# A change to a kernel

A Trainium2 kernel in raw Bass. Each change is traced through the code before it is run; then its result is given, and at the end why.

## The inputs

From the reference program:

~~~python
D_MODEL = 1024
BATCH = 1
SEQ = 512
DEPTH = 2
D_MIX = D_MODEL
HG_HEADS = 4
HG_DK = 128
HG_DV = 128
HG_W = HG_HEADS * HG_DV
HG_CHUNK = 64
NSA_HEADS = 8
NSA_KV_HEADS = 2
NSA_DH = 64
NSA_G = NSA_HEADS // NSA_KV_HEADS
NSA_W = NSA_HEADS * NSA_DH
KV_W = NSA_KV_HEADS * NSA_DH
CMP_BLOCK = 32
CMP_STRIDE = 16
CMP_HIDDEN = 128
SLC_BLOCK = 64
SLC_TOPK = 16
SLC_Q_BLOCK = 64
WINDOW = 512
Q_BLOCK = 128
FORCE_SCORE = 1e4
ROPE_THETA = 500000.0
ROPE_DIM = NSA_DH // 4
PLE_DIM = 256
RMS_EPS = 1e-6
IN_SPLITS = (HG_W,) * 5 + (NSA_W,) + (KV_W,) * 6 + (3 * NSA_HEADS, NSA_W)
IN_COLS = 5 * HG_W + NSA_W + 6 * KV_W + 3 * NSA_HEADS + NSA_W
MEM_LEN = 256
CONV_WIDTH = 256
CONV_K = 3
RET_HEADS = 4
RET_QK_DIM = 64
RET_V_DIM = 128
RET_CHUNK = 128
RET_QK = RET_HEADS * RET_QK_DIM
RET_V = RET_HEADS * RET_V_DIM
ROPE_BASE = 10000.0
SG_GROUPS = 4
SG_GROUP_DIM = 64
SG_WIDTH = SG_GROUPS * SG_GROUP_DIM
SG_CHUNK = 128
N_BRANCH = 3
XA_HEADS = 4
XA_HEAD_DIM = D_MODEL // XA_HEADS
def setup_inputs(seed=0):
    out = dict(first_inputs(seed))
    for name, value in second_inputs(seed + 1).items():
        if name != "x":
            out[name + "_2"] = value
    return out
def setup_inputs(seed=0):
    import zlib
    import numpy as np
    out = dict(_drawn_inputs(seed))
    spreads = {}
    factors = {'hgrn_onorm_g': 3.812,
     'nsa_qnorm_g': 8.0,
     'nsa_knorm_g': 8.0,
     'cmp_pe': 4.693,
     'ple_norm_g': 4.327,
     'ret_gn_2': 7.25,
     'sg_ln_2': 8.0,
     'norm_xa_2': 8.0,
     'norm_mem_2': 8.0,
     'norm_ffn_2': 2.951,
     'final_norm_2': 2.854}
    for name, (base, spread) in spreads.items():
        noise = np.random.default_rng([zlib.crc32(name.encode()), seed]).standard_normal(out[name].shape)
        drawn = base * np.exp(spread * noise) if base else spread * noise
        out[name] = __import__('jax').numpy.asarray(drawn.astype(out[name].dtype))
    for name, factor in factors.items():
        out[name] = (out[name] * factor).astype(out[name].dtype)
    return out
~~~

## The kernel

This version passes the check below. Parts that the changes do not touch are left out, as marked.

~~~python
from contextlib import ExitStack
import numpy as np
import concourse.bass as bass
from concourse import mybir
F32 = mybir.dt.float32
F32R = mybir.dt.float32r
BF16 = mybir.dt.bfloat16
U8 = mybir.dt.uint8
ALU = mybir.AluOpType
ACT = mybir.ActivationFunctionType
AX = mybir.AxisListType.X
P = 128
DEPTH = 2
D = 1024
T = 512
TT = T // P
KD = D // P
# ... lines 18 to 20 left out
HG = 4
LEVELS = 7
KV_LEVEL = LEVELS - 2
NH, NKV, DH = 8, 2, 64
NG = NH // NKV
NCMP = (T - 32) // 16 + 1
GROUP = (slice(0, DH), slice(DH, 2 * DH))
# ... lines 28 to 47 left out
    one = {}
# ... lines 49 to 55 left out
    two = {}
# ... lines 57 to 75 left out
def tm_chunks(w, c0, cols, tiles=KD, step=2, k0=0):
    return [(w, k, min(step, k0 + tiles - k), c0, cols) for k in range(k0, k0 + tiles, step)]
class Signal:
    def __init__(self, sem, before, per):
        self.sem, self.before, self.per = sem, before, per
        self.made = self.seen = 0
    def up(self):
        self.made += 1
        return self.sem, 1
    def at(self, l, n):
        return self.sem, l * self.per + (self.before + n)
    def next(self, l):
        self.seen += 1
        return self.at(l, self.seen)
    def last(self, l):
        return self.at(l, self.made)
class Groups:
    def __init__(self, steps, groups_of, banks, filled, emptied):
        self.place, used, turn = {}, [0] * 8, {}
        for step in steps:
# ... lines 96 to 102 left out
    def ps(self, name):
        return self.banks[self.place[name][0]]
# ... lines 105 to 107 left out
    def full(self, name):
        return self.f[self.place[name][0]].up()
# ... lines 110 to 112 left out
    def empty(self, name):
        return self.e[self.place[name][0]].up()
    def evacuated(self, name, l):
        b, n = self.place[name]
        return self.e[b].at(l, n + 1)
# ... lines 118 to 121 left out
    for i, step in enumerate(main[first:]):
# ... lines 123 to 132 left out
HEADS = [TT // (qt + 1) for qt in range(TT)]
UNITS = [(qt, g, br) for qt in range(TT) for g in range(NKV) for br in range(2)]
ROWS = [(u, i) for u, (qt, _, _) in enumerate(UNITS) for i in range(NG // HEADS[qt])]
TURNS = [(u, kt) for u, (qt, _, _) in enumerate(UNITS) for kt in range(qt + 1)]
P_ROWS, TURN_SLOTS, TURN_LEAD = 10, 3, 2
def rows_of(u):
    return [j for j, (v, _) in enumerate(ROWS) if v == u]
def attention_steps():
    out, t, j, scored, shared, compressed = [], 0, 0, [], [], []
    def product(t):
        u, kt = TURNS[t]
        qt, g, br = UNITS[u]
# ... lines 145 to 151 stand in the diff
            compressed = compressed_steps(0)
        slot = []
        u, kt = TURNS[t]
        qt, g, br = UNITS[u]
        turned = all(i in weighed for i in rows_of(u))
        if turned:
            slot += [("turn", t)]
            t += 1
            if qt and kt == 0 and (g, br) == (0, 0):
                compressed = compressed_steps(qt)
        slot += [("exp", i) for i in scored]
        weigh, shared, scored = shared, scored, []
# ... lines 164 to 183 left out
def place(steps, at, more, ahead=False):
    i = steps.index(at) + (not ahead)
    steps[i:i] = more
def steps_one():
# ... lines 188 to 213 left out
    main, last = attention_steps()
    main.insert(1, ("c_key",))
    for gate, before in ((("nz_exp", 2), ("exp", 1)), (("nz_exp", 3), ("exp", 2)), (("nz_gate", 2), ("weigh", 1)), (("nz_gate", 3), ("weigh", 2))):
# ... lines 217 to 233 left out
    for i, (step, after) in enumerate(zip(steps, steps[1:])):
# ... lines 235 to 343 left out
    up = [x for f in range(FT) for x in (("fm", "u", f, ("w1_2", 0, KD, f * P, P)), ("fm", "w", f, ("w3_2", 0, KD, f * P, P)))]
# ... lines 345 to 386 left out
        hh, qt = step[1:]
# ... lines 388 to 393 left out
def build(nc, d, out, counts):
    made = []
    with ExitStack() as ctx:
# ... lines 397 to 405 left out
        xlo = sb("xlo", [P, KD, T], F32R)
        ident = sb("ident", [P, P])
        eps = sb("eps", [P, 1])
        ones = sb("ones", [P, 1])
        mix_gains = sb("mix_gains", [P, 2 * DEPTH + 1, KD])
        ple_gains = sb("ple_gains", [P, DEPTH, KD])
        all_gains2 = sb("all_gains2", [P, DEPTH, 3, KD])
        gmix = sb("gmix", [P, KD])
        gple = sb("gple", [P, KD])
        zero = sb("zero", [P, 1])
        ss = sb("ss", [P, TT])
        rstd = sb("rstd", [P, TT])
# ... lines 418 to 423 stand in the diff
        tA, tB, tC, tD = (sb(f"t{c}", [P, T]) for c in "ABCD")
        diag = tD[:, :].rearrange("p (t q) -> p t q", t=TT)
        row = tD
        assert nc.sbuf_base == turned_at + TURN_SLOTS * 2 * T * 4
        Pt = nc.alloc_sbuf_tensor_at("Pt", [P, TURN_SLOTS, 2, T], F32R, offset=turned_at)
        banks = [ctx.enter_context(nc.psum_tensor(f"bank{b}", [P, 512], F32)) for b in range(8)]
        one = ExitStack()
        k1 = {n: sb("k1_" + n, [P, w], where=one) for n, w in d["w1"].items() if n not in ("ident", "causal")}
# ... lines 432 to 448 left out
        decays_at = nc.sbuf_base
        decays = sb("decays", [P, 4, T], where=one)
        eB, kdx, qdec, kdec = (decays[:, i, :] for i in range(4))
# ... lines 452 to 462 left out
        gts = sb("gts", [P, TT, 3, NH], where=one)
# ... lines 464 to 469 left out
        rsc = sb("rsc", [32, 2], where=one)
        mx = sb("mx", [P, NH], where=one)
        nm = sb("nm", [P, 4, HEADS[0]], where=one)
        sums = sb("sums", [P, 8, NG], where=one)
        coef = sb("coef", [P, 8, NG], where=one)
        sumc = sb("sumc", [P, NH], where=one)
        qTn = qT
# ... lines 477 to 487 stand in the diff
        y = (qdec, kdec)
        with ExitStack() as early:
            bT = sb("bT", [P, HG, T], where=early)
            paired_at = nc.sbuf_base
            kT = sb("kT", [P, HG, T], where=early)
            ghg = sb("ghg", [P, TT, T], where=early)
            v = sb("v", [P, TT, T], where=early)
            q = sb("q", [P, TT, NG, NKV, DH], where=early)
        kk2 = nc.alloc_sbuf_tensor_at("kk2", [P, TT, 2, NKV, 2 * DH], F32, offset=paired_at)
# ... lines 497 to 516 left out
        two = ExitStack()
# ... lines 518 to 568 left out
        def signal(name, credit=0):
            s = sem(name)
            per = [counts.get((name, st), 0) for st in (1, 2)]
            pair = [Signal(s, credit, per[0]), Signal(s, credit + DEPTH * per[0], per[1])]
            for st, one_ in enumerate(pair):
                made.append((name, st + 1, one_))
            return pair
# ... lines 576 to 596 left out
        class Ring:
# ... lines 598 to 610 left out
            def hi(self, l, j):
# ... lines 612 to 624 left out
        ss_done = signal("ss_done")
        rs_done = signal("rs_done")
        mem_diag = signal("mem_diag")[1]
        rep_ready = signal("rep_ready")
        fg_b, fg_c, fg_d, fg_k, fg_t = (signal(f"forget_{c}")[0] for c in "bcdkt")
        b_ready = signal("b_ready")[0]
        go_ready, z_gated = signal("go_ready")[0], signal("z_gated")[0]
        d_ready, e_ready, qk_ready = signal("d_ready")[0], signal("e_ready")[0], signal("qk_ready")[0]
        prep_exp, prep_done = signal("prep_exp")[0], signal("prep_done")[0]
# ... lines 634 to 640 stand in the diff
        sg_ready, rot_ready, qx_ready, yb_ready, sgw_ready = (signal(n)[1] for n in ("sg_ready", "rot_ready", "qx_ready", "yb_ready", "sgw_ready"))
        xq_ready = signal("xq_ready")[1]
        ya_ready, g_ready, px_ready = (signal(n)[1] for n in ("ya_ready", "g_ready", "px_ready"))
        mg_ready = [signal(n)[1] for n in ("mg_low_ready", "mg_high_ready")]
        p_loaded = sem("p_loaded")
        mem_loaded = sem("mem_loaded")
# ... lines 647 to 650 left out
        def tensor_one(pe, l):
# ... lines 652 to 655 left out
            def turn(name, tiles, src, m=P):
# ... lines 657 to 659 left out
                mm.then_inc(*G.full(name))
            def product(step, names, rows, k_of):
                _, kind, i, n, (_, k0, nk, _, cols) = step
                s = chunk(step)
                for tt in range(TT):
# ... lines 665 to 675 left out
                    if i == n - 1:
                        mm.then_inc(*G.full(names[tt]))
            def product_turned(step, names):
                _, kind, i, n, (_, k0, nk, _, cols) = step
                s = chunk(step)
                for m in range(NG):
# ... lines 682 to 692 left out
                    if i == n - 1:
                        mm.then_inc(*G.full(names[m]))
# ... lines 695 to 796 left out
            def kv_product(hh):
# ... lines 798 to 806 left out
                mm.then_inc(*G.full(name))
            def step_hg_out(step):
# ... lines 809 to 819 left out
                mm.then_inc(*G.full(name))
# ... lines 821 to 839 left out
            def step_c_in(step):
                w = step[1]
                if w == 0:
# ... lines 843 to 845 left out
                    pe.transpose(G.ps(("pe",))[:, 0:P], pe_raw[:, :], ident[:, :]).then_inc(*G.full(("pe",)))
                for g in range(NKV):
                    turn(("ct", w, g), TT, lambda tt: kvc[:, tt, 2 * w + g].rearrange("p a d -> p (a d)"))
            def step_c_hid(step):
# ... lines 850 to 861 left out
                if i == 1:
                    mm.then_inc(*G.full(name))
            def step_c_back(step):
# ... lines 865 to 871 left out
                mm.then_inc(*G.full(name))
            def step_c_out(step):
                for w in range(2):
                    pe.wait_ge(*G.evacuated(("cb", w), l))
                pe.wait_ge(*G.free(("co",), l))
                for w in range(2):
                    for g in range(NKV):
                        mm = pe.matmul(G.ps(("co",))[0:NCMP, (2 * w + g) * DH:(2 * w + g + 1) * DH],
                                       hid[:, w, g * NCMP:(g + 1) * NCMP], w2[:, w, :], start=True, stop=True)
                mm.then_inc(*G.full(("co",)))
            def step_c_key(step):
                pe.wait_ge(*kc_ready.next(l))
                pe.wait_ge(*G.free(("ck",), l))
                pe.transpose(G.ps(("ck",))[:, 0:P], kcn.rearrange("p g d -> p (g d)"), ident[:, :]).then_inc(*G.full(("ck",)))
            def step_c_score(step):
                qt = step[1]
                name = ("cs", qt)
                if qt == 0:
                    pe.wait_ge(*G.evacuated(("ck",), l))
                pe.wait_ge(*G.free(name, l))
                for m in range(NG):
                    mm = pe.matmul(G.ps(name)[:, m * P:(m + 1) * P], qTn[:, m, qt * P:(qt + 1) * P], kcT, start=True, stop=True)
# ... lines 894 to 912 stand in the diff
                (qt, g, br), name = UNITS[u], ("s", j)
                n, heads = (qt + 1) * P, HEADS[qt]
                if j == 0:
                    pe.wait_ge(*G.evacuated(("qr", NG - 1), l))
                pe.wait_ge(*G.free(name, l))
                for w in range(heads):
                    a = qhl[:, g * NG + i * heads + w, qt * P:(qt + 1) * P]
                    pe.matmul(G.ps(name)[:, w * n:(w + 1) * n], a, khh[:, g, br, 0:n], start=(w == 0), stop=False)
                    pe.matmul(G.ps(name)[:, w * n:(w + 1) * n], a, kll[:, g, br, 0:n], start=False, stop=False)
                diagonal = G.ps(name)[:, 0:heads * n].rearrange("p (w k) -> p w k", w=heads)[:, :, qt * P:n]
                pe.matmul(diagonal, identb[:, :], causal[:, :].unsqueeze(1).to_broadcast([P, heads, P]), start=False, stop=True)\
                    .then_inc(*G.full(name))
            def step_turn(step):
# ... lines 926 to 928 left out
                if kt == 0:
                    pe.wait_ge(*pn_ready.at(l, rows_of(u)[-1] + 1))
# ... lines 931 to 933 left out
                mm.then_inc(*G.full(name))
            def step_value(step):
                t = step[1]
                u, kt = TURNS[t]
                qt, g, br = UNITS[u]
# ... lines 939 to 946 left out
                pe.matmul(G.ps(name)[:, :], vhi[:, kt, br, :], Pt[:, slot, 1, :], start=False, stop=False).then_inc(*v_done.up())
# ... lines 948 to 956 left out
        def scalar_one(act, l):
# ... lines 958 to 962 left out
            sigs = dict(act_step=act_step[0], hi=hi_done[0], ex=exp_done[0], sq=sq_done[0], ss=ss_done[0], rs=rs_done[0])
            def link(ins):
                ins.then_inc(*sigs["act_step"].up())
                act.wait_ge(*sigs["act_step"].last(l))
            def one_over(x):
                act.wait_ge(*sigs["act_step"].last(l))
                link(nc.scalar.activation(x, x, ACT.Ln, bias=1.0))
                return nc.scalar.activation(x, x, ACT.Exp, scale=-1.0)
            def gate(name, cols=T, src=None, scale=-1.0):
# ... lines 972 to 983 left out
                nc.scalar.activation(et[:, i, 0:cols], src, ACT.Exp, scale=scale).then_inc(*sigs["act_step"].up())
                one_over(et[:, i, 0:cols]).then_inc(*sigs["ex"].up())
            def square_place():
                i = n_sq[0]
                n_sq[0] += 1
                act.wait_ge(*(sigs["ss"].at(l, i - 1) if i >= 2 else fg_t.at(l, HG)))
                return sq[:, i % 2, :]
            def root(dst, src, count, cols, sums_made):
                if sums_made:
                    act.wait_ge(*sigs["ss"].at(l, sums_made))
                if sigs["rs"].made:
                    act.wait_ge(*sigs["rs"].last(l))
                rows = src.shape[0]
                link(nc.scalar.activation(lnv[0:rows, 0:cols], src, ACT.Ln, scale=1.0 / count, bias=eps[0:rows, :]))
                nc.scalar.activation(dst, lnv[0:rows, 0:cols], ACT.Exp, scale=-0.5).then_inc(*sigs["rs"].up())
            def scaled(dst, name, by):
                act.wait_ge(*G.filled(name, l))
                nc.scalar.activation(dst, G.ps(name)[:, :], ACT.Identity, scale=by).then_inc(*G.empty(name))
            def copy_group(dst, name, src=None):
                act.wait_ge(*G.filled(name, l))
                nc.scalar.copy(dst, G.ps(name)[:, :] if src is None else src).then_inc(*G.empty(name))
            def hi(dst, name, src=None):
                act.wait_ge(*G.filled(name, l))
                nc.scalar.copy(dst, G.ps(name)[:, :] if src is None else src).then_inc(*sigs["hi"].up())
            sums_made = [0]
            def step_sums(step):
                which = step[1]
                for tt in range(TT):
# ... lines 1012 to 1015 left out
                    ins = nc.scalar.activation(sq[:, :, :].rearrange("p a t -> p (a t)"), h[:, tt, :], ACT.Square, accum_out=ss[:, tt:tt + 1])
# ... lines 1017 to 1054 left out
            def step_tm(step):
# ... lines 1056 to 1058 left out
                for tt in range(TT):
# ... lines 1060 to 1075 left out
                    elif kind == "nq":
# ... lines 1077 to 1081 left out
                        nc.scalar.activation(place, G.ps(name)[:, :], ACT.Square, scale=r).then_inc(*G.empty(name))
                        sums_made[0] += 1
                    elif kind == "kc":
# ... lines 1085 to 1087 left out
                        nc.scalar.activation(kvc[:, tt, :, 1, :], src, ACT.Identity, scale=r).then_inc(*G.empty(name))
                    elif kind in ("ks", "kw"):
                        br = 0 if kind == "ks" else 1
                        act.wait_ge(*G.filled(name, l))
                        nc.scalar.activation(kk[:, tt, br, :], G.ps(name)[:, 0:P], ACT.Identity, scale=r)
                        ins = nc.scalar.activation(vv[:, tt, br, :], G.ps(name)[:, P:2 * P], ACT.Identity, scale=r)
                        if br:
                            ins = nc.scalar.activation(gts[:, tt].rearrange("p b h -> p (b h)"), G.ps(name)[:, 2 * P:2 * P + 24],
                                                       ACT.Exp, scale=minus_r)
                        ins.then_inc(*G.empty(name))
# ... lines 1098 to 1123 left out
            def step_hg_out(step):
# ... lines 1125 to 1127 left out
                nc.scalar.activation(place, G.ps(name)[:, :], ACT.Square).then_inc(*sigs["sq"].up())
# ... lines 1129 to 1140 left out
            def step_q_rope(step):
                for n in range(NG):
                    act.wait_ge(*G.filled(("qr", n), l))
                    for g, part in enumerate(GROUP):
                        nc.scalar.copy(qhl[part, g * NG + n, :], G.ps(("qr", n))[part, :]).then_inc(*sigs["hi"].up())
# ... lines 1146 to 1149 left out
            def step_k_pair(step):
                act.wait_ge(*k_ready.next(l))
                for x in range(2):
                    ins = nc.scalar.copy(kk2[:, :, :, :, x * DH:(x + 1) * DH].rearrange("p t b g d -> p (t b g) d"),
                                         kk[:, :, :, :].rearrange("p t b (g d) -> p (t b g) d", g=NKV))
                ins.then_inc(*k_paired.up())
# ... lines 1156 to 1160 left out
            def step_c_in(step):
                w = step[1]
                if w == 0:
                    copy_group(peT[:, :, :].rearrange("p w j -> p (w j)"), ("pe",), G.ps(("pe",))[:, 0:32])
                act.wait_ge(*G.evacuated(("ct", w, 1), l))
                nc.scalar.copy((chl0, chl1)[w][:, :, 0, :], cin.rearrange("p j g c -> p j (g c)")).then_inc(*sigs["hi"].up())
            def step_c_hid(step):
                if step[2] == 1:
# ... lines 1169 to 1180 stand in the diff
            def step_c_key(step):
                act.wait_ge(*G.filled(("ck",), l))
                nc.scalar.copy(kcT[0:DH, 0:NCMP], G.ps(("ck",))[0:DH, 0:NCMP])
                nc.scalar.copy(kcT[DH:P, DH:DH + NCMP], G.ps(("ck",))[DH:P, 0:NCMP]).then_inc(*G.empty(("ck",)))
# ... lines 1185 to 1196 stand in the diff
                qt = UNITS[u][0]
                name, n, heads = ("s", j), (qt + 1) * P, HEADS[qt]
                if j == 8:
                    act.wait_ge(*vs_ready.at(l, 2))
                if j >= P_ROWS:
                    before = ROWS[j - P_ROWS][0]
                    act.wait_ge(*G.filled(("t", TURNS.index((before, UNITS[before][0]))), l))
                act.wait_ge(*nm_ready[0].next(l))
                for w in range(heads):
                    at = slice(w * n, (w + 1) * n)
                    ins = nc.scalar.activation(p_row(j)[:, at], G.ps(name)[:, at], ACT.Exp, bias=nm[:, j % 4, w:w + 1],
                                               accum_out=sums[:, u % 8, i * heads + w:i * heads + w + 1])
                ins.then_inc(*G.empty(name))
            def step_turn(step):
# ... lines 1211 to 1213 left out
                hi(Pt[:, t % TURN_SLOTS, 0, :], ("t", t))
            def step_y_part(step):
                qt, g = step[1:]
                if g == NKV - 1:
                    act.wait_ge(*G.evacuated(("o_a", qt, g), l))
                    nc.scalar.copy(xhi[:, HG:KD, qt * P:(qt + 1) * P], y[qt % 2].rearrange("p (n q) -> p n q", n=NG)).then_inc(*sigs["hi"].up())
            table = {"sums": step_sums, "z_exp": step_gate, "nz_exp": step_gate,
                     "turn_low": step_turn_low, "turn_high": step_turn_high, "fm": step_fm,
# ... lines 1222 to 1228 stand in the diff
                    high_part(act, l, chunks1, ring1, number1[step] + HIGH_LEAD)
                if step[0] in table:
                    table[step[0]](step)
        def vector_one(dve, l):
            G = G1
            tt_, ts, stt = nc.vector.tensor_tensor, nc.vector.tensor_scalar, nc.vector.scalar_tensor_tensor
            step_sig, hi_s, ex, sq_s, ss_s, rs = dve_step[0], hi_done[0], exp_done[0], sq_done[0], ss_done[0], rs_done[0]
            n_et, n_sq = [0], [0]
            def link(ins):
                ins.then_inc(*step_sig.up())
                dve.wait_ge(*step_sig.last(l))
# ... lines 1240 to 1244 left out
            def lo(dst, name, part, src=None, gain=None):
                dve.wait_ge(*hi_s.next(l))
                ps = G.ps(name)[:, :] if src is None else src
                if gain is None:
                    tt_(dst, ps, part.bitcast(F32), ALU.subtract).then_inc(*G.empty(name))
                else:
                    stt(dst, ps, gain, part.bitcast(F32), ALU.mult, ALU.subtract).then_inc(*G.empty(name))
# ... lines 1252 to 1264 left out
            def step_sums(step):
                dve.wait_ge(*rs.next(l))
                if step[1] == "mix":
                    nc.vector.tensor_copy(diag, rstd[:, :].unsqueeze(2).to_broadcast([P, TT, P])).then_inc(*rep_ready[0].up())
                    link(tt_(squared[:, :], rstd[:, :], rstd[:, :], ALU.mult))
            def step_rows(step):
                name = ("rows", step[1])
                dve.wait_ge(*G.filled(name, l))
                nc.vector.tensor_copy(row[:, :], G.ps(name)[:, :]).then_inc(*G.empty(name))
                dve.wait_ge(*G.evacuated(name, l))
            def step_fm(step):
# ... lines 1276 to 1279 left out
                tt_(fx[step[2]], G.ps(name)[:, :], row[:, :], ALU.mult).then_inc(*G.empty(name))
            def step_forget_early(step):
# ... lines 1282 to 1287 left out
                tt_(c, a, x, ALU.subtract).then_inc(*fg_k.up())
                ts(t, a, c1, lowest, ALU.add, ALU.max)
                link(ts(a, a, c1a, None, ALU.add))
                stt(a, a, -1.0, a, ALU.mult, ALU.min).then_inc(*fg_c.up())
            def step_forget_late(step):
# ... lines 1293 to 1297 left out
                for c in range(TT):
                    at = slice(c * P, (c + 1) * P)
                    ins = nc.vector.tensor_tensor_scan(bT[:, hh, at], ones[:, :].to_broadcast([P, P]), t[:, at], 0.0, ALU.mult, ALU.add)
                ins.then_inc(*b_ready.up())
            def step_tm(step):
# ... lines 1303 to 1305 left out
                for tt in range(TT):
                    name = (kind, tt)
                    ps = G.ps(name)[:, :] if name in G.place else None
                    if kind == "nq":
# ... lines 1310 to 1312 left out
                        nc.vector.tensor_reduce(ssq[:, tt, :].rearrange("p (n g) -> p g n", g=NKV),
                                                place.rearrange("p (g n d) -> p g n d", g=NKV, n=NG), AX, ALU.add).then_inc(*ss_s.up())
                    elif kind == "nz":
                        dve.wait_ge(*G.filled(name, l))
                        tt_(nzs[:, tt, :], ps, row[:, :], ALU.mult).then_inc(*G.empty(name))
# ... lines 1318 to 1424 left out
            def step_q_norm(step):
# ... lines 1426 to 1429 left out
                tt_(q3, q3, qg[:, :].unsqueeze(1).to_broadcast([P, TT * NH, DH]), ALU.mult).then_inc(*q_ready.up())
            def step_q_rot(step):
                dve.wait_ge(*G.evacuated(("qn", NG - 1), l))
# ... lines 1433 to 1443 left out
            def step_q_rope(step):
                for n in range(NG):
                    for g, part in enumerate(GROUP):
                        dve.wait_ge(*hi_s.next(l))
                        ins = tt_(qhl[GROUP[1 - g], g * NG + n, :], G.ps(("qr", n))[part, :], qhl[part, g * NG + n, :].bitcast(F32), ALU.subtract)
                    ins.then_inc(*G.empty(("qr", n)))
# ... lines 1450 to 1469 left out
            def step_c_in(step):
# ... lines 1471 to 1474 left out
                for g in range(NKV):
                    name = ("ct", w, g)
                    dve.wait_ge(*G.filled(name, l))
                    for a in range(2):
                        rows = slice(a * DH, (a + 1) * DH)
                        tok = G.ps(name)[rows, :].rearrange("p (c j a) -> p a j c", j=8, a=2)[:, a]
                        for b in range(2):
                            pe8 = peT[rows, w, 8 * b:8 * b + 8].unsqueeze(2).to_broadcast([DH, 8, NCMP])
                            ins = tt_(cin[rows, 8 * b:8 * b + 8, g, :], tok[:, :, b:b + NCMP], pe8, ALU.add)
                    ins.then_inc(*G.empty(name))
                dve.wait_ge(*hi_s.next(l))
                x = (chl0, chl1)[w]
                tt_(x[:, :, 1, :], cin.rearrange("p j g c -> p j (g c)"), x[:, :, 0, :].bitcast(F32), ALU.subtract).then_inc(*clo_ready.up())
            def step_c_back(step):
                name = ("cb", step[1])
                e = et_place()[:, 0:2 * NCMP]
                tt_(hid[:, step[1], :], e, G.ps(name)[:, 0:2 * NCMP], ALU.mult).then_inc(*G.empty(name))
            def step_c_out(step):
                place = sq[0:NCMP, n_sq[0] % 2, 0:P]
                n_sq[0] += 1
                dve.wait_ge(*sq_s.next(l))
# ... lines 1496 to 1504 stand in the diff
                name = ("cs", qt)
                dve.wait_ge(*G.filled(name, l))
                ps = G.ps(name)[:, :].rearrange("p (n g c) -> p g n c", n=NG, g=NKV)
                for g in range(NKV):
                    ins = tt_(cs[:, g * NG:(g + 1) * NG, :], ps[:, g, :, 0:NCMP], bias.to_broadcast([P, NG, NCMP]), ALU.add)
                ins.then_inc(*G.empty(name))
                dve.wait_ge(*G.evacuated(name, l))
                link(nc.vector.tensor_reduce(mx[:, :], cs, AX, ALU.max))
                tt_(cs, cs, mx[:, :].unsqueeze(2).to_broadcast([P, NH, NCMP]), ALU.subtract).then_inc(*cs_ready.up())
            def step_c_weigh(step):
# ... lines 1515 to 1526 stand in the diff
                name, heads = ("s", j), HEADS[qt]
                n = heads * (qt + 1) * P
                dve.wait_ge(*G.filled(name, l))
                nc.vector.tensor_reduce(nm[:, j % 4, 0:heads], G.ps(name)[:, 0:n].rearrange("p (w k) -> p w k", w=heads), AX, ALU.max,
                                        negate=True).then_inc(*nm_ready[0].up())
            def step_recip(step):
                j = step[1]
# ... lines 1534 to 1547 stand in the diff
            def step_y_part(step):
                qt, g = step[1:]
                name, part = ("o_a", qt, g), slice(g * DH, (g + 1) * DH)
                at = slice(qt * P, (qt + 1) * P)
                by_head = lambda t: t.rearrange("p (n q) -> p n q", n=NG)
                dve.wait_ge(*G.filled(name, l))
                tt_(by_head(y[qt % 2][part, :]), by_head(G.ps(name)[part, :]), nzs[part, :, at], ALU.mult).then_inc(*G.empty(name))
                if g == NKV - 1:
                    dve.wait_ge(*hi_s.next(l))
                    tt_(xlo[:, HG:KD, at], by_head(y[qt % 2]), xhi[:, HG:KD, at].bitcast(F32), ALU.subtract).then_inc(*y_done.up())
# ... lines 1558 to 1560 left out
                name = ("fl", step[1])
                at = h[:, step[1], 0:T]
                dve.wait_ge(*G.filled(name, l))
                tt_(at, at, G.ps(name)[:, :], ALU.add).then_inc(*G.empty(name))
            table = {"fill_add": step_fill_add, "sums": step_sums, "z_gate": step_z_gate, "nz_gate": step_nz_gate,
                     "turn_low": step_turn_low, "turn_high": step_turn_high, "rows": step_rows, "fm": step_fm,
# ... lines 1567 to 1574 stand in the diff
        def tensor_two(pe, l):
            G, ring = G2, ring2
            def chunk(step):
                pe.wait_ge(*ring.split(l, number2[step]))
                return number2[step] % SLOTS
            def turn(name, tiles, src):
# ... lines 1581 to 1583 left out
                mm.then_inc(*G.full(name))
            def normed(name, tiles, src, dg):
# ... lines 1586 to 1588 left out
                mm.then_inc(*G.full(name))
# ... lines 1590 to 1635 left out
            def step_fm(step):
                name = step[1:3]
                s = chunk(step)
                if name not in HALVED_TWO:
                    pe.wait_ge(*G.free(name, l))
                    fm_part(name, s, range(KD)).then_inc(*G.full(name))
# ... lines 1642 to 1645 left out
                fm_part(name, s, range(HALF, KD)).then_inc(*G.full(name))
# ... lines 1647 to 1813 left out
        def scalar_two(act, l):
            G = G2
            eu, n_et, n_sq, n_read, sums_made = [None, None], [0], [0], [0], [0]
            step_sig, hi_s, ex, sq_s, ss_s, rs = act_step[1], hi_done[1], exp_done[1], sq_done[1], ss_done[1], rs_done[1]
            def link(ins):
                ins.then_inc(*step_sig.up())
                act.wait_ge(*step_sig.last(l))
# ... lines 1821 to 1852 left out
            def hi(dst, name, src=None):
# ... lines 1854 to 1858 left out
            def copy_group(dst, name, src=None):
                act.wait_ge(*G.filled(name, l))
                nc.scalar.copy(dst, G.ps(name)[:, :] if src is None else src).then_inc(*G.empty(name))
# ... lines 1862 to 1892 left out
                    nc.scalar.activation(mmT[:, 0, k, :], G.ps(("mm", k))[:, 0:MEM], ACT.Identity, scale=gmem[:, k:k + 1]).then_inc(*hi_s.up())
# ... lines 1894 to 2029 left out
        def vector_two(dve, l):
            G = G2
            tt_, ts, stt = nc.vector.tensor_tensor, nc.vector.tensor_scalar, nc.vector.scalar_tensor_tensor
            step_sig, hi_s, ex, sq_s, ss_s, rs = dve_step[1], hi_done[1], exp_done[1], sq_done[1], ss_done[1], rs_done[1]
            n_et, n_sq = [0], [0]
            def link(ins):
                ins.then_inc(*step_sig.up())
                dve.wait_ge(*step_sig.last(l))
# ... lines 2038 to 2092 left out
            def step_mem(step):
                dve.wait_ge(*rs.next(l))
                for tt in range(MT):
                    ins = ts(diag[:, tt, :], ident[:, :], rsm[:, tt:tt + 1], None, ALU.mult)
                ins.then_inc(*mem_diag.up())
                for k in range(KD):
                    lo(mmT[:, 1, k, :], ("mm", k), mmT[:, 0, k, :], src=G.ps(("mm", k))[:, 0:MEM], gain=gmem[:, k:k + 1])
# ... lines 2100 to 2143 left out
            def step_tm(step):
# ... lines 2145 to 2147 left out
                for tt in range(MT if kind[:2] == "xv" else TT):
# ... lines 2149 to 2160 left out
                    elif kind == "qk":
# ... lines 2162 to 2172 left out
                        ins = tt_(qkr[:, tt, :, 32:64], part[2], part[3], ALU.add)
# ... lines 2174 to 2389 left out
        def _(pool):
            nc.gpsimd.memset(zero[:, :], 0.0).then_inc(zero_ready, 1)
            pool.wait_ge(zero_ready, 1)
            def attention(l):
                for br in range(2):
                    pool.wait_ge(*G1.evacuated((("ks", "kw")[br], TT - 1), l))
                pool.wait_ge(*G1.evacuated(("qr", NG - 1), l))
                nc.gpsimd.tensor_tensor(vhi[:, :, :, :].rearrange("p t b c -> p (t b c)"), vv[:, :, :, :].rearrange("p t b c -> p (t b c)"),
                                        zero[:, :].to_broadcast([P, TT * 2 * P]), ALU.add).then_inc(*vs_ready.up())
                pool.wait_ge(*vs_ready.at(l, 1))
                nc.gpsimd.tensor_tensor(vlo[:, :, :, :].rearrange("p t b c -> p (t b c)"), vv[:, :, :, :].rearrange("p t b c -> p (t b c)"),
                                        vhi[:, :, :, :].rearrange("p t b c -> p (t b c)").bitcast(F32), ALU.subtract).then_inc(*vs_ready.up())
# ... lines 2402 to 2409 stand in the diff
                    s, n = j % SLOTS, nk * cols
                    pool.wait_ge(*ring.hi(l, j))
                    step = n if w in HALF_TIME else PIECE
                    for at in range(0, n, step):
                        part = slice(at, min(at + step, n))
                        ins = nc.gpsimd.tensor_tensor(wlo[:, s, part], raw[:, s, part], whi[:, s, part].bitcast(F32), ALU.subtract)
                    ins.then_inc(lo_split, 1)
# ... lines 2417 to 2422 left out
        floor, top, e2, share = (lbs[:, 2 * i:2 * i + 2, :] if i < 3 else lbt[:, :, 2, :] for i in range(4))
        last = DEPTH - 1
        @block.vector
        def _(dve):
            steps = [0]
            def link(ins):
                steps[0] += 1
                ins.then_inc(setup_step, 1)
                dve.wait_ge(setup_step, steps[0])
            tt_, ts = nc.vector.tensor_tensor, nc.vector.tensor_scalar
# ... lines 2433 to 2441 left out
            tt_(e2, lbraw[:, :, :], big.unsqueeze(1).to_broadcast([P, 2, HG]), ALU.subtract).then_inc(made_ready, 1)
# ... lines 2443 to 2450 left out
            ts(e2, floor, 1e-37, NEG, ALU.is_lt, ALU.mult).then_inc(made_ready, 1)
# ... lines 2452 to 2454 left out
            tt_(lbt[:, :, 2, :], lbt[:, :, 0, :], lbt[:, :, 1, :], ALU.subtract).then_inc(made_ready, 1)
# ... lines 2456 to 2477 left out
        def _(act):
# ... lines 2479 to 2491 left out
            for k in range(HALF):
# ... lines 2493 to 2495 left out
                nc.scalar.activation(xhi[:, k, :], banks[HIGH[k]][:, :], ACT.Identity, scale=mix_gains[:, 0, k:k + 1]).then_inc(first_hi, 1)
# ... lines 2497 to 2532 left out
    one, two, masks = constants()
# ... lines 2534 to 2555 left out
~~~

## The check

Each version is built for the chip and then run in the instruction-level simulator with its race detector on. The run must end, and the outputs must be finite and agree with the reference within bounds. A version can fail by a data race, a semaphore race, a deadlock, NaN or inf, wrong values, a read of memory that it has not written, or a refusal by the build. The simulator fills memory that was never written with NaN and refuses most reads of bytes that still belong to an earlier tile.

## Change 1, to the kernel above

~~~diff
--- before.py
+++ after.py
@@ -145,7 +145,7 @@
         after = [("c_val", qt, g), ("y_part", qt, g)] if br == 1 and kt == qt else []
         return [("value", t)] + after
     def compressed_steps(qt):
-        return [("c_score", qt), ("c_exp", qt), ("c_weigh", qt), None, ("c_turn", qt)]
+        return [("c_score", qt), ("c_exp", qt), ("c_weigh", qt), ("c_split", qt), ("c_turn", qt)]
     weighed, sent, late = set(), set(), set()
     while t < len(TURNS):
         if not out:
@@ -418,6 +418,7 @@
         minus = sb("minus", [P, TT])
         squared = sb("squared", [P, TT])
         lnv = sb("lnv", [P, 32])
+        et_at = nc.sbuf_base
         et = sb("et", [P, 2, T])
         turned_at = nc.sbuf_base
         sq = sb("sq", [P, 2, T])
@@ -477,11 +478,12 @@
         cin = dE[:, :, :].rearrange("p a t -> p (a t)")[:, 0:16 * 2 * NCMP].rearrange("p (j g c) -> p j g c", j=16, g=2)
         cs = eB[:, 0:NH * NCMP].rearrange("p (h c) -> p h c", h=NH)
         ce = kdx[:, 0:NH * NCMP].rearrange("p (h c) -> p h c", h=NH)
-        pcT = et[0:32, :, :]
+        pcT = nc.alloc_sbuf_tensor_at("pcT", [P, 2, 2 * P], F32R, offset=et_at)
+        cparts = xlo[:, HG:KD, T - P:T].rearrange("p k (b a c) -> p k b a c", b=2, a=2)
         hid = Ql[:, 0, 0:4 * NCMP].rearrange("p (w c) -> p w c", w=2)
         hboth = Ql[0:4 * NCMP, :, 2 * P:4 * P]
         kcn = Ql[:, 1, 0:P].rearrange("p (g d) -> p g d", g=NKV)
-        vc = eB[0:32, 256:256 + P].rearrange("p (g d) -> p g d", g=NKV)
+        vcp = nc.alloc_sbuf_tensor_at("vcp", [P, 2, P], F32R, offset=decays_at + (T + 256) * 4)
         kcT = eB[:, 384:512]
         kvc = decays[:, :, :].rearrange("p i (w a d) -> p i w a d", a=2, d=DH)
         p_raw = kk[:, :, :, :].rearrange("p t b c -> p t (b c)")
@@ -634,7 +636,7 @@
         q_ready, k_ready, qr_ready, kc_ready = (signal(n)[0] for n in ("q_ready", "k_ready", "qr_ready", "kc_ready"))
         k_paired = signal("k_paired")[0]
         cin_ready, clo_ready = signal("cin_ready")[0], signal("clo_ready")[0]
-        cs_ready, ce_done, cp_ready = (signal(n)[0] for n in ("cs_ready", "ce_done", "cp_ready"))
+        cs_ready, ce_done, cp_ready, cs_split, cg_ready = (signal(n)[0] for n in ("cs_ready", "ce_done", "cp_ready", "cs_split", "cg_ready"))
         nm_ready = signal("nm_ready")
         cf_ready, pn_ready, v_done, vs_ready, y_done = (signal(n)[0] for n in ("cf_ready", "pn_ready", "v_done", "vs_ready", "y_done"))
         gate_ready, mb_ready = signal("gate_ready")[1], signal("mb_ready")[1]
@@ -894,19 +896,24 @@
                 mm.then_inc(*G.full(name))
             def step_c_turn(step):
                 qt = step[1]
-                pe.wait_ge(*cp_ready.next(l))
+                pe.wait_ge(*cs_split.next(l))
                 for g in range(NKV):
                     name = ("cp", qt, g)
                     pe.wait_ge(*G.free(name, l))
-                    for m in range(NG):
-                        mm = pe.transpose(G.ps(name)[0:NCMP, m * P:(m + 1) * P], ce[:, NG * g + m, :], ident[:, :])
+                    for x in range(NG // 2):
+                        mm = pe.transpose(G.ps(name)[:, x * P:(x + 1) * P], cparts[:, NG // 2 * g + x].rearrange("p b a c -> p (b a c)").bitcast(F32), ident[:, :])
                     mm.then_inc(*G.full(name))
             def step_c_val(step):
                 qt, g = step[1:]
                 name = ("o_a", qt, g)
                 pe.wait_ge(*G.evacuated(("cp", qt, g), l))
-                pe.matmul(G.ps(name)[:, :], vc[0:NCMP].rearrange("p g d -> p (g d)"), pcT[0:NCMP, g, :], start=False, stop=True)\
-                    .then_inc(*G.full(name))
+                if qt == 0 and g == 0:
+                    pe.wait_ge(*G.evacuated(("co",), l))
+                for b, half in enumerate(GROUP):
+                    o = G.ps(name)[:, :].rearrange("p (x b q) -> p b x q", x=NG // 2, b=2)[:, b]
+                    for a in range(2):
+                        mm = pe.matmul(o, vcp[half, a, :], pcT[half, g, :], start=False, stop=(a == 1))
+                mm.then_inc(*G.full(name))
             def step_score(step):
                 j = step[1]
                 u, i = ROWS[j]
@@ -1169,12 +1176,16 @@
                     copy_group(hboth[:, step[1], :], ("ch", step[1]), G.ps(("ch", step[1]))[0:4 * NCMP, 0:2 * P])
             def step_c_back(step):
                 gate(("cb", step[1]), 2 * NCMP)
+                if step[1] == 1:
+                    nc.scalar.activation(vcp[:, :, :], ident[:, :].unsqueeze(1).to_broadcast([P, 2, P]), ACT.Identity, scale=0.0)
+                    link(nc.scalar.activation(kcT, ident[:, :], ACT.Identity, scale=0.0))
             def step_c_out(step):
                 place = square_place()
                 act.wait_ge(*G.filled(("co",), l))
                 ps = G.ps(("co",))
-                link(nc.scalar.activation(kcT, ident[:, :], ACT.Identity, scale=0.0))
-                nc.scalar.copy(vc[0:NCMP].rearrange("p g d -> p (g d)"), ps[0:NCMP, P:2 * P])
+                for at in range(0, P, 32):
+                    ins = nc.scalar.copy(vcp[at:at + NCMP, 0, :], ps[0:NCMP, P:2 * P])
+                ins.then_inc(*sigs["hi"].up())
                 nc.scalar.activation(place[0:NCMP, 0:P], ps[0:NCMP, 0:P], ACT.Square).then_inc(*sigs["sq"].up())
                 sums_made[0] += 1
                 root(rsc[0:NCMP, :], ssc[0:NCMP, :], DH, 2, sums_made[0])
@@ -1185,12 +1196,15 @@
             def step_c_exp(step):
                 act.wait_ge(*cs_ready.next(l))
                 nc.scalar.activation(ce, cs, ACT.Exp).then_inc(*ce_done.up())
+            def step_c_split(step):
+                act.wait_ge(*cp_ready.next(l))
+                nc.scalar.copy(cparts[:, :, :, 0, 0:NCMP], ce.rearrange("p (k b) c -> p k b c", b=2)).then_inc(*sigs["hi"].up())
             def step_c_turn(step):
                 qt = step[1]
                 if qt == 0:
                     act.wait_ge(*et_read[0].at(l, 2 * TT))
                 for g in range(NKV):
-                    copy_group(pcT[0:NCMP, g, :], ("cp", qt, g), G.ps(("cp", qt, g))[0:NCMP, :])
+                    copy_group(pcT[:, g, :], ("cp", qt, g), G.ps(("cp", qt, g))[:, 0:2 * P])
             def step_exp(step):
                 j = step[1]
                 u, i = ROWS[j]
@@ -1222,7 +1236,7 @@
                      "forget_early": step_forget_early, "forget_late": step_forget_late, "tm": step_tm, "p_turn": step_p_turn, "hg_prep": step_hg_prep,
                      "hg_level": step_hg_level, "hg_out": step_hg_out, "hg_turn": step_hg_turn,
                      "q_root": step_q_root, "q_norm": step_q_norm, "q_rope": step_q_rope, "k_norm": step_k_norm, "k_pair": step_k_pair, "k_turn": step_k_turn, "c_in": step_c_in,
-                     "c_hid": step_c_hid, "c_back": step_c_back, "c_out": step_c_out, "c_key": step_c_key, "c_exp": step_c_exp, "c_turn": step_c_turn,
+                     "c_hid": step_c_hid, "c_back": step_c_back, "c_out": step_c_out, "c_key": step_c_key, "c_exp": step_c_exp, "c_split": step_c_split, "c_turn": step_c_turn,
                      "exp": step_exp, "turn": step_turn, "y_part": step_y_part}
             for step in followed(steps1):
                 if step in number1:
@@ -1496,9 +1510,13 @@
                 nc.vector.tensor_reduce(ssc[0:NCMP, :], place.rearrange("p (g d) -> p g d", g=NKV), AX, ALU.add).then_inc(*ss_s.up())
                 dve.wait_ge(*rs.next(l))
                 tt_(kcn[0:NCMP], G.ps(("co",))[0:NCMP, 0:P].rearrange("p (g d) -> p g d", g=NKV),
-                    rsc[0:NCMP, :].unsqueeze(2).to_broadcast([NCMP, NKV, DH]), ALU.mult).then_inc(*G.empty(("co",)))
-                dve.wait_ge(*G.evacuated(("co",), l))
+                    rsc[0:NCMP, :].unsqueeze(2).to_broadcast([NCMP, NKV, DH]), ALU.mult).then_inc(*step_sig.up())
+                dve.wait_ge(*step_sig.last(l))
                 tt_(kcn[0:NCMP], kcn[0:NCMP], kg[0:NCMP, 0, :].unsqueeze(1).to_broadcast([NCMP, NKV, DH]), ALU.mult).then_inc(*kc_ready.up())
+                dve.wait_ge(*hi_s.next(l))
+                for at in range(0, P, 32):
+                    ins = tt_(vcp[at:at + NCMP, 1, :], G.ps(("co",))[0:NCMP, P:2 * P], vcp[0:NCMP, 0, :].bitcast(F32), ALU.subtract)
+                ins.then_inc(*G.empty(("co",)))
             def step_c_score(step):
                 qt = step[1]
                 bias = k1["cbias"][:, qt * NCMP:(qt + 1) * NCMP].unsqueeze(1)
@@ -1515,12 +1533,17 @@
                 qt = step[1]
                 bias = k1["cbias"][:, qt * NCMP:(qt + 1) * NCMP].unsqueeze(1)
                 dve.wait_ge(*ce_done.next(l))
-                link(stt(ce, bias.to_broadcast([P, NH, NCMP]), 0.0, ce, ALU.is_ge, ALU.mult))
+                if qt == 0:
+                    link(stt(ce, bias.to_broadcast([P, NH, NCMP]), 0.0, ce, ALU.is_ge, ALU.mult))
                 link(nc.vector.tensor_reduce(sumc[:, :], ce, AX, ALU.add))
-                link(ts(sumc[:, :], sumc[:, :], 1e-30, None, ALU.max))
+                if qt == 0:
+                    link(ts(sumc[:, :], sumc[:, :], 1e-30, None, ALU.max))
                 link(nc.vector.reciprocal(sumc[:, :], sumc[:, :]))
                 link(tt_(sumc[:, :], sumc[:, :], gts[:, qt, 0, :], ALU.mult))
                 tt_(ce, ce, sumc[:, :].unsqueeze(2).to_broadcast([P, NH, NCMP]), ALU.mult).then_inc(*cp_ready.up())
+            def step_c_split(step):
+                dve.wait_ge(*hi_s.next(l))
+                tt_(cparts[:, :, :, 1, 0:NCMP], ce.rearrange("p (k b) c -> p k b c", b=2), cparts[:, :, :, 0, 0:NCMP].bitcast(F32), ALU.subtract).then_inc(*cs_split.up())
             def step_score(step):
                 j = step[1]
                 qt = UNITS[ROWS[j][0]][0]
@@ -1534,14 +1557,7 @@
                 u, i = ROWS[j]
                 heads = HEADS[UNITS[u][0]]
                 dve.wait_ge(*G.evacuated(("s", j), l))
-                nc.vector.reciprocal(coef[:, u % 8, i * heads:(i + 1) * heads], sums[:, u % 8, i * heads:(i + 1) * heads]).then_inc(*step_sig.up())
-            def step_weigh(step):
-                j = step[1]
-                u, i = ROWS[j]
-                qt, g, br = UNITS[u]
-                m = slice(i * HEADS[qt], (i + 1) * HEADS[qt])
-                dve.wait_ge(*step_sig.last(l))
-                tt_(coef[:, u % 8, m], coef[:, u % 8, m], gts[:, qt, 1 + br, g * NG:(g + 1) * NG][:, m], ALU.mult).then_inc(*cf_ready.up())
+                nc.vector.reciprocal(coef[:, u % 8, i * heads:(i + 1) * heads], sums[:, u % 8, i * heads:(i + 1) * heads]).then_inc(*cf_ready.up())
             def step_turn(step):
                 t = step[1]
                 lo(Pt[:, t % TURN_SLOTS, 1, :], ("t", t), Pt[:, t % TURN_SLOTS, 0, :])
@@ -1567,8 +1583,8 @@
                      "forget_early": step_forget_early, "forget_late": step_forget_late, "tm": step_tm, "p_turn": step_p_turn, "hg_prep": step_hg_prep,
                      "hg_level": step_hg_level, "hg_kv": step_hg_kv, "hg_out": step_hg_out, "hg_turn": step_hg_turn,
                      "q_root": step_q_norm, "q_rot": step_q_rot, "q_rope": step_q_rope, "k_norm": step_k_norm, "k_turn": step_k_turn, "c_in": step_c_in,
-                     "c_back": step_c_back, "c_out": step_c_out, "c_score": step_c_score, "c_weigh": step_c_weigh,
-                     "score": step_score, "recip": step_recip, "weigh": step_weigh, "turn": step_turn, "y_part": step_y_part}
+                     "c_back": step_c_back, "c_out": step_c_out, "c_score": step_c_score, "c_weigh": step_c_weigh, "c_split": step_c_split,
+                     "score": step_score, "recip": step_recip, "turn": step_turn, "y_part": step_y_part}
             for step in sums_behind(followed(steps1)):
                 if step[0] in table:
                     table[step[0]](step)
@@ -2402,8 +2418,12 @@
                 for j, (u, i) in enumerate(ROWS):
                     heads, n = HEADS[UNITS[u][0]], (UNITS[u][0] + 1) * P
                     pool.wait_ge(*cf_ready.at(l, j + 1))
+                    qt, g, br = UNITS[u]
+                    share = coef[:, u % 8, i * heads:(i + 1) * heads]
+                    nc.gpsimd.tensor_tensor(share, share, gts[:, qt, 1 + br, g * NG + i * heads:g * NG + (i + 1) * heads], ALU.mult).then_inc(*cg_ready.up())
+                    pool.wait_ge(*cg_ready.at(l, j + 1))
                     row = p_row(j)[:, 0:heads * n].rearrange("p (w k) -> p w k", w=heads)
-                    nc.gpsimd.tensor_tensor(row, row, coef[:, u % 8, i * heads:(i + 1) * heads].unsqueeze(2).to_broadcast([P, heads, n]), ALU.mult).then_inc(*pn_ready.up())
+                    nc.gpsimd.tensor_tensor(row, row, share.unsqueeze(2).to_broadcast([P, heads, n]), ALU.mult).then_inc(*pn_ready.up())
             before_attention = number1[("fill", 0, FILL[0])] + SLOTS - 2
             def parts(l, chunks, ring):
                 for j, (w, _, nk, _, cols) in enumerate(chunks):
~~~

### Trace

1. The hunks in order.
 - `compressed_steps`: `None` becomes `("c_split", qt)`.
 - `et_at` records the base of `et`.
 - `pcT` becomes [P,2,256] F32R at `et_at`; `cparts` is a view of `xlo[:, 4:8, 384:512]`; `vcp` [P,2,128] F32R sits at `decays` element 768; `vc` goes.
 - New signals: `cs_split`, `cg_ready`.
 - PE: `c_turn` transposes `cparts` in 2 pieces per group; `c_val` does 4 matmuls with K=64 and waits for `co`.
 - ACT: zeroing moves to `c_back(1)`; `c_out` writes 4 copies of v and raises `hi`; new `c_split`; `c_turn` copies 256 columns; table.
 - DVE: `c_out` adds v's low part and moves `empty(co)`; `c_weigh` masks and clamps only at qt 0; new `c_split`; `weigh` removed, `recip` raises `cf_ready`; table.
 - Pool: multiplies `coef` by `gts`, with a `cg_ready` wait.

2. Placement of `vcp`. NCMP = 480//16+1 = 31. `kdx` is elements 512..1023 of `decays`; `ce` covers 512..759, `vcp` 768..1023, `cs` 0..247, `kcT` 384..511. `y` uses the other two rows. No overlap inside attention. `vcp` does cover `kvc` tile 1, w indices 2 and 3. Could the zeroing hit `kvc` while PE still reads it? ACT zeroes after `gate(("cb", 1), ...)`, whose result needs the hidden layer of w=1, which needs `c_in(1)`, whose `turn(("ct", w, g), ...)` is the only printed reader. `cb` 1 cannot be produced before those transposes complete, since matmuls complete in program order. The `kcT` range (tile 0, index 3) closes likewise. `link` then makes ACT wait before `c_out` writes over the zeros.

3. `vcp` contents. For at = 0, 32, 64, 96, ACT writes `vcp[at:at+31, 0, :]` from PSUM partitions 0..30, then `hi`. DVE waits `hi_s.next(l)` and writes `vcp[..., 1, :]` as PSUM minus high part: one PSUM input, one SBUF input at partition 0, output at a quadrant start. Legal. Rows 31, 63, 95, 127 stay zero in both planes. `empty(co)` is still raised once, now last. ACT's PSUM reads precede `rs`, so they do not meet DVE's. The old wait between the two `kcn` writes is replaced by `dve.wait_ge(*step_sig.last(l))`.

4. Could the `hi` count slip? ACT raises one new `hi` in `c_out` and one in each `c_split`; DVE consumes one in each of the same steps. Both engines walk `steps1`, so each `next` meets its partner. `counts` supplies the per-layer total to every `Signal`, the new ones included.

5. `c_split`. ACT waits `cp_ready`, writes `cparts[:, :, :, 0, 0:31]` from `ce`; DVE waits `hi`, writes plane 1, raises `cs_split`; PE waits `cs_split.next(l)`. Shapes are [P,4,2,31] on all operands: three free dimensions, matching the three 3-D patterns the Trainium skill's scalar-operands page names for `s3s3d3_tt`; partitions are counted separately.
 Overwriting at qt+1: ACT's `c_turn(qt)` waits `filled` of both `cp` groups before ACT reaches `c_split(qt+1)`, so PE has read. `ce` at qt+1: `c_exp` waits `cs_ready`, raised by DVE after its `c_split(qt)` in its queue.

6. Is `xlo[:, 4:8, 384:512]` free? The input products read it; `c_score(0)` follows them on PE, and DVE's `cp_ready` descends from `filled(("cs", 0))`. `y_part(3, 1)` later writes the same columns, after `o_a` (3,1) is full, hence after `c_turn(3)`. Parts of the fill steps and aliases are left out; the printed lines show no other reader there. Column 31 of each block keeps the old low part of the input, finite, and meets a zero row of `vcp`: it adds 0.

7. Arithmetic of `c_turn` and `c_val`. Head 4g+m lies at k = 2g+x, b with m = 2x+b. Transposing gives rows 64b+32a+c and columns 128x+q. `pcT[half, g, :]` for b holds both parts of heads 2x+b; both planes of `vcp[half]` are applied, so (p_hi+p_lo)(v_hi+v_lo) results. `o` selects columns (x, b, q) at that b: 256 elements against 256 moving. All four heads are reached. `start=False` adds to what `value` left. The bytes suffice: 2×256 floats = 2048 B inside `et`'s 4096.

8. Is a matmul here illegal or colliding? Stationary and moving operands both start at 0, then both at 64: aligned. However, K=64 halves are two row tiles, and both write one bank and the same quadrants, back to back with no wait. The Trainium skill's PSUM page says such writes from different row tiles must not run at the same time and raise `PSUM_COLLISION`. The columns are disjoint, but the page says a different address still collides. The printed lines do not separate the a=1 matmul of b=0 from the a=0 matmul of b=1. Whether the check models overlap between two matmuls of the one in-order PE queue is not shown. This stays open as a possible B.

9. `pcT` over `et`. ACT's `c_turn` at qt 0 still waits `et_read[0].at(l, 2 * TT)`, eight reads. The gate steps that write `et` run on ACT's own queue; `cb` reads by DVE lead to `hid`, then `co`, which ACT waits on. More partitions are covered, but by the same full-tile readers. PE's reads of `pcT` at qt precede the next overwrite? ACT rewrites at qt+1 after `filled(("cp", qt+1, g))`. The order of `c_val(qt)` and `c_turn(qt+1)` on PE comes from the step list, part of which is left out. The diff does not move `c_turn`, since `c_split` takes the slot of `None`.

10. PE's view of `vcp`: at qt 0, g 0 it waits `evacuated(("co",))`, raised by DVE after `hi`, which covers ACT's zeros and copies. Every later `c_val` follows on PE.

11. `c_weigh`: only rows with no visible block need the mask; those are queries below 31, all in qt 0. For qt 1..3 the row maximum is a real score, masked entries go to exp of a large negative number, and the sum is at least 1, so the reciprocal is finite.

12. The removed `weigh`. `main` still names `("weigh", 1)` for the placing of `nz_gate`; DVE skips it through `if step[0] in table`. Row j gives one `cf_ready` and Pool waits j+1, j = 0..43. Pool's slice `g*NG + i*heads` equals the old `[:, m]`. It writes `share` in place, waits `cg_ready` j+1, then uses it on the same partitions. `share` is local to `attention`.
 `coef` slot reuse at u=8, j=12: `exp` 12 waits for the turn of row 2's unit, u=2, whose PE step waited `pn_ready` for that unit, later than u=0. At j=28 (u=12, slot 4) the waited row is 18, in unit 9. Closed.

13. Deadlock? ACT's `c_split` waits on DVE's `c_weigh`, one slot earlier; DVE's `c_split` waits on ACT's same step; PE's `c_turn` is later. Every new wait looks back in the list.

14. Ranking: nothing found is certain to fail. The one open hazard is the pair of row tiles in `c_val`, only possible; next is an unseen use of `xlo`. The riskiest new access is `cparts` over `xlo`, closed on the printed lines by `act.wait_ge(*cp_ready.next(l))` and by ACT's `filled` wait in `c_turn`. The forecast is a pass.

Verdict before the run: it passes the check (chance of passing: 70 in 100).

### Result

The version failed with a data race.

~~~text
PsumBankConflict: PSUM bank conflict (core 0): PE WRITE(bank2) and the earlier PE WRITE(bank2) both use PSUM bank 2, partitions 0-31, and nothing orders them: the earlier instruction is PE instruction #1445 and engine PE is only synchronized with PE instructions through #1419. PSUM collision: two Tensor Engine matmuls from different row tiles (stationary operands at SBUF partitions 0 and 64, tiling mode 64x128) write the same PSUM bank quadrant (partitions 0-127 and 0-127) without ordering. The PE array runs different row tiles of one tiling mode concurrently; on trn2 this is NRT error 1004 (PSUM_COLLISION) at 4 or more fp32 columns per matmul and silently wrong sums at 1-2 columns.
Prior Instruction I-13898 :  PE Matmult out=[dt.float32@bank2_set:[[512, 128], [256, 2], [1, 128]]] in=[dt.float32r@pcT_51_set:[[512, 64], [1, 256]], dt.float32r@vcp_52_set+128:[[256, 64], [1, 128]]] start_tensor_calc=False stop_tensor_calc=True tile_size=(64, 128) tile_position=(0, 0) 
Current Instruction I-13899 :  PE Matmult out=[dt.float32@bank2_set+128:[[512, 128], [256, 2], [1, 128]]] in=[dt.float32r@pcT_51_set+32768:[[512, 64], [1, 256]], dt.float32r@vcp_52_set+16384:[[256, 64], [1, 128]]] start_tensor_calc=False stop_tensor_calc=False tile_size=(64, 128) tile_position=(64, 0) 
~~~

## Trying a fix

Step 8 of the trace found this fault and left it open. I-13898 is the matmul of `c_val` with b=0 and a=1, at tile_position (0, 0) and the end of its half; I-13899 is b=1, a=0, at (64, 0). Both write bank2, with PE synchronized only through #1419. A repair can make the second row tile wait for completion of the first.

~~~diff
--- before.py
+++ after.py
@@ -637,5 +637,5 @@
         k_paired = signal("k_paired")[0]
         cin_ready, clo_ready = signal("cin_ready")[0], signal("clo_ready")[0]
-        cs_ready, ce_done, cp_ready, cs_split, cg_ready = (signal(n)[0] for n in ("cs_ready", "ce_done", "cp_ready", "cs_split", "cg_ready"))
+        cs_ready, ce_done, cp_ready, cs_split, cg_ready, cv_done = (signal(n)[0] for n in ("cs_ready", "ce_done", "cp_ready", "cs_split", "cg_ready", "cv_done"))
         nm_ready = signal("nm_ready")
         cf_ready, pn_ready, v_done, vs_ready, y_done = (signal(n)[0] for n in ("cf_ready", "pn_ready", "v_done", "vs_ready", "y_done"))
@@ -914,4 +914,7 @@
                     for a in range(2):
                         mm = pe.matmul(o, vcp[half, a, :], pcT[half, g, :], start=False, stop=(a == 1))
+                    if b == 0:
+                        mm.then_inc(*cv_done.up())
+                        pe.wait_ge(*cv_done.last(l))
                 mm.then_inc(*G.full(name))
             def step_score(step):
~~~

The increment sits on the last b=0 matmul, and PE waits for it before the first b=1 matmul, so the two row tiles no longer meet in the bank. Each `c_val` adds one count, eight per layer, sized through `counts` like the other signals. The wait looks back on PE's own queue, so it cannot deadlock. Risks are one more semaphore and a later fault, such as an unseen user of the `xlo` columns, that this race hid. Chance of passing: 82 in 100.

The patched version stopped with an error in the simulator.

~~~text
RuntimeError: I-13904: start=False matmul into bank2 outside an open accumulation group in that PSUM bank (none started, already stopped, or the data belongs to another group): missing start=True?
~~~

### A second try, on top of the first

The race report is gone, so the ordering of the first try took effect; the new message shows a fault of change 1 which the race had hidden. I-13904 is a start=False matmul into bank2 outside an open accumulation group, most likely the b=1, a=0 matmul of `c_val`. The `value` matmuls leave the group of ("o_a", qt, g) open with `stop=False`. The first version ended it with one `stop=True` matmul. Change 1 wrote `stop=(a == 1)` inside the loop over b, so b=0, a=1 stops the group and two matmuls still follow. The first report agrees: I-13898 has stop_tensor_calc=True and I-13899 False. A repair can put the one stop on the very last matmul. `step_score` already does this over several column slices of a bank: its one stop covers only the diagonal columns.

~~~diff
--- before.py
+++ after.py
@@ -913,5 +913,5 @@
                     o = G.ps(name)[:, :].rearrange("p (x b q) -> p b x q", x=NG // 2, b=2)[:, b]
                     for a in range(2):
-                        mm = pe.matmul(o, vcp[half, a, :], pcT[half, g, :], start=False, stop=(a == 1))
+                        mm = pe.matmul(o, vcp[half, a, :], pcT[half, g, :], start=False, stop=(a == 1 and b == 1))
                     if b == 0:
                         mm.then_inc(*cv_done.up())
~~~

The group that `value` opened stays open through three of the four matmuls and closes with the fourth, which also carries `G.full(name)`. The b=0 columns get no stop of their own, like most score columns, which are read without complaint. The semaphore between the row tiles stays. What remains is a fault after this point: other users of the `xlo` columns, or accuracy of the shared mask and clamp. Chance of passing: 82 in 100.

The patched version passed the check.

The run confirms both parts together: the first report is gone once `cv_done` orders the row tiles, and the group stays open with a single stop. It cures the race and gives up the overlap of the b=0 and b=1 matmuls; the patched version was not run on a chip. "shared mask and clamp" is wrong: both stand under `if qt == 0:` and run for that tile alone. That `value` opens the group rests on left-out lines.

## Why change 1 failed

Two TensorE writes need more than queue order when they come from different row tiles of one tiling mode and meet in one bank and quadrant. The message states this rule itself. Before the change, `c_val` issued one matmul from `vc[0:NCMP]`, so no second row tile existed. A chip would be harmed too: the Trainium skill's PSUM page measured error 1004 for such pairs at four or more fp32 columns, and these write 256 (this kernel on a chip: not run).

The second fault has its own rule. For these matmuls, whose outputs span all 128 partitions, the check takes `stop=True` as the end of the accumulation group in the whole bank, and refuses a later `start=False` matmul there, even on other columns. On trn2 the same page finds no observable effect of the last-matmul flag, so this rule is the check's. The second try alters that flag alone and so only satisfies the check; the fault that a chip would meet is cured by the wait of the first try. The old single matmul of `c_val` was also the last writer, so its stop could not come too early.

The trace in hindsight. Step 8 found the exact pair and cited the rule, then left it open: "Whether the check models overlap between two matmuls of the one in-order PE queue is not shown." That assumed queue order might separate them. The cited rule already concerns two TensorE writes, which always share that queue. The step should have closed as a collision on every pass through `c_val`.

Step 14 repeated the error: "nothing found is certain to fail" and "only possible". The printed `for b, half in enumerate(GROUP)`, with `GROUP` at 0 and 64 and one `o` bank, was enough.

Step 7 counted columns and followed `start=False`, but did not ask which of the four matmuls carries the stop. `stop=(a == 1)` inside the loop over b is true twice.

The other hazard of step 14, an unseen use of `xlo`, did not appear: the patched version keeps the same `cparts` and passes.

To carry over. When one matmul is split into several whose operands lie in different row tiles of one tiling mode, such as K=64 at partitions 0 and 64, check whether their outputs share a PSUM bank and quadrant with no wait or explicit drain between; disjoint columns and the common PE queue do not make that safe. For the check, see too that no matmul of the group follows the one with the stop flag.
